# A change to a kernel

A Trainium2 kernel in raw Bass. Each change is traced through the code before it is run; then its result is given, and at the end why.

## The inputs

From the reference program:

~~~python
D_MODEL = 1024
BATCH = 1
SEQ = 1024
DEPTH = 1
CHUNK = 64
HEAD_DIM = 64
A_HEADS = 8
A_KV_HEADS = 2
A_GROUP = A_HEADS // A_KV_HEADS
WINDOW = 128
WINDOW_CHUNKS = WINDOW // CHUNK
BAND = WINDOW_CHUNKS * CHUNK
B_HEADS = 4
B_V_DIM = 2 * HEAD_DIM
Q_BLOCK = 128
A_Q = A_HEADS * HEAD_DIM
A_KV = A_KV_HEADS * HEAD_DIM
B_QK = B_HEADS * 2 * HEAD_DIM
B_V = B_HEADS * B_V_DIM
D_MIX = A_Q + B_V
D_IN = A_Q + 2 * A_KV + 2 * B_QK + B_V
SPLITS = [A_Q, A_Q + A_KV, A_Q + 2 * A_KV, A_Q + 2 * A_KV + B_QK, A_Q + 2 * A_KV + 2 * B_QK]
N_BUCKETS = 32
MAX_DISTANCE = 128
D_FF = 2816
CONV_WIDTH = 3
D_PLE = 256
NEG_INF = -1e30
EPS = 1e-6
kernel_name = 'hybrid_swa_sink_diffattn_convffn_block'
_drawn_inputs = setup_inputs
def setup_inputs(seed: int = 0) -> dict:
    key = jax.random.key(seed)
    ks = jax.random.split(key, 20)
    f32 = jnp.float32
    nrm = lambda k, shp, sc: jax.random.normal(k, shp, f32) * sc
    return {
        'x': nrm(ks[0], (BATCH, SEQ, D_MODEL), 1.0),
        'p': nrm(ks[1], (DEPTH, BATCH, SEQ, D_PLE), 1.0),
        'w_in': nrm(ks[2], (DEPTH, D_MODEL, D_IN), D_MODEL ** -0.5),
        'w_out': nrm(ks[3], (DEPTH, D_MIX, D_MODEL), D_MIX ** -0.5),
        'sinks': nrm(ks[4], (DEPTH, A_HEADS), 0.5),
        'lambda_q': nrm(ks[5], (DEPTH, 2, HEAD_DIM), 0.1),
        'lambda_k': nrm(ks[6], (DEPTH, 2, HEAD_DIM), 0.1),
        'subln_gain': 1.0 + nrm(ks[7], (DEPTH, B_V_DIM), 0.02),
        'rel_bias': nrm(ks[8], (N_BUCKETS, A_HEADS + B_HEADS), 0.5),
        'norm_mix': 1.0 + nrm(ks[9], (DEPTH, D_MODEL), 0.02),
        'norm_ffn': 1.0 + nrm(ks[10], (DEPTH, D_MODEL), 0.02),
        'norm_ple': 1.0 + nrm(ks[11], (DEPTH, D_MODEL), 0.02),
        'w_ffn_in': nrm(ks[12], (DEPTH, D_MODEL, 2 * D_FF), D_MODEL ** -0.5),
        'conv_w': nrm(ks[13], (DEPTH, CONV_WIDTH, D_FF), CONV_WIDTH ** -0.5),
        'conv_b': nrm(ks[14], (DEPTH, D_FF), 0.01),
        'w_ffn_out': nrm(ks[15], (DEPTH, D_FF, D_MODEL), D_FF ** -0.5),
        'w_ple': nrm(ks[16], (DEPTH, D_PLE, D_MODEL), D_PLE ** -0.5),
        'w_ple_gate': nrm(ks[17], (DEPTH, D_MODEL, D_MODEL), D_MODEL ** -0.5),
        'norm_final': 1.0 + nrm(ks[18], (D_MODEL,), 0.02),
    }
def setup_inputs(seed=0):
    import zlib
    import numpy as np
    out = dict(_drawn_inputs(seed))
    spreads = {}
    factors = {'sinks': 64.0,
     'subln_gain': 5.159,
     'norm_mix': 2.819,
     'norm_ffn': 4.352,
     'norm_ple': 64.0,
     'conv_b': 25.338,
     'norm_final': 8.444}
    for name, (base, spread) in spreads.items():
        noise = np.random.default_rng([zlib.crc32(name.encode()), seed]).standard_normal(out[name].shape)
        drawn = base * np.exp(spread * noise) if base else spread * noise
        out[name] = __import__('jax').numpy.asarray(drawn.astype(out[name].dtype))
    for name, factor in factors.items():
        out[name] = (out[name] * factor).astype(out[name].dtype)
    return out
~~~

## The kernel

This version passes the check below. Parts that the changes do not touch are left out, as marked.

~~~python
import math
from contextlib import ExitStack
import numpy as np
import concourse.bass as bass
from concourse import mybir
F32 = mybir.dt.float32
F32R = mybir.dt.float32r
ALU = mybir.AluOpType
ACT = mybir.ActivationFunctionType
AX = mybir.AxisListType
P = 128
D = 1024
SEQ = 1024
KD = D // P
NT = SEQ // P
CHUNK = 64
NCH = SEQ // CHUNK
HD = 64
AH, AKV, BH = 8, 2, 4
NB, MAXD = 32, 128
DFF = 2816
NF = DFF // P
DPLE = 256
KP = DPLE // P
EPS = 1e-6
LAMBDA_INIT = 0.8 - 0.6 * math.exp(-0.3 * 0)
Q_SCALE = HD ** -0.5
QA0, KA0, VA0 = 0, 512, 640
QB0, KB0, VB0 = 768, 1280, 1792
HALF = 512
REL0 = 255
NREL = 384
FAR_BUCKET = NB // 2 - 1
LOWEST = -3.0e38
HIGHEST = 3.0e38
MASKED = 1e30
SPLIT3 = ((0, 0), (0, 1), (1, 0))
def bucket_one_hot():
    rel = np.arange(NREL) - REL0
    nb = NB // 2
    n = np.abs(rel)
    exact = nb // 2
    nf = np.maximum(n, 1).astype(np.float32)
    large = exact + (np.log(nf / np.float32(exact)) / np.float32(math.log(MAXD / exact))
                     * np.float32(nb - exact)).astype(np.int32)
    large = np.minimum(large, nb - 1)
    bucket = np.where(rel > 0, nb, 0) + np.where(n < exact, n, large)
    return (bucket[None, :] == np.arange(NB)[:, None]).astype(np.float32)
def build(nc, x, p, w_in, w_out, sinks, lambda_q, lambda_k, subln_gain, rel_bias, norm_mix, norm_ffn,
# ... lines 50 to 52 left out
    early = ExitStack()
    attn = ExitStack()
    late = ExitStack()
    def sb(stack, name, shape, dt=F32):
        return stack.enter_context(nc.sbuf_tensor(name, shape, dt))
    sems = {}
    def sem(name):
        sems[name] = ctx.enter_context(nc.semaphore(name))
        return sems[name]
    first = ExitStack()
    act_t = sb(first, "act_t", [P, 2, KD, SEQ], F32R)
    first.close()
    act_f = sb(ctx, "act_f", [P, 2 * KD * SEQ])
    ident = sb(ctx, "ident", [P, P])
    cols = sb(ctx, "cols", [P, 4 * NF])
    stat = sb(ctx, "stat", [P, 64])
    ps = ctx.enter_context(nc.psum_tensor("ps", [P, 8, HALF], F32))
    psf = ps[:, :, :].rearrange("p b n -> p (b n)")
    k_a = sb(attn, "k_a", [P, 2, SEQ], F32R)
    v_a = sb(attn, "v_a", [P, 2 * NT, 2, P], F32R)
    w_raw = sb(attn, "w_raw", [P, KD, P])
    wq = sb(attn, "wq", [P, 12 * D], F32R)
    w_sl = wq[:, 0:4 * D].rearrange("p (s l k n) -> p s l k n", s=2, l=2, k=KD)
    qk = wq[:, 4 * D:12 * D].rearrange("p (s u l n) -> p s u l n", s=2, u=2, l=2)
    v_b = sb(attn, "v_b", [P, NT, BH, 2 * P], F32R)
    small = sb(attn, "small", [P, 64])
    sinkt = sb(attn, "sinkt", [P, 8])
    lamt = sb(attn, "lamt", [P, 8])
    farc = sb(attn, "farc", [P, BH])
    x_in = sb(early, "x_in", [P, 2, D])
    xs0 = sb(early, "xs0", [P, 2, D])
    g_mix = sb(early, "g_mix", [P, D])
    wv_raw = sb(early, "wv_raw", [P, 2, KD, P])
    prow = sb(early, "prow", [P, P])
    oneh = sb(early, "oneh", [NB, NREL])
    relb = sb(early, "relb", [NB, AH + BH])
    brow = sb(early, "brow", [AH + BH, NREL])
    lqk = sb(early, "lqk", [P, 4, HD])
    sink_row = sb(early, "sink_row", [P, AH])
    early.close()
    e_t = sb(attn, "e_t", [P, 2, 2, SEQ])
    a_t = sb(attn, "a_t", [P, 2, SEQ], F32R)
    bias_b = sb(attn, "bias_b", [P, BH, 2 * P])
    bias_a = sb(attn, "bias_a", [P, 2, 2, P])
    g_sub = sb(attn, "g_sub", [P, P])
    o_sb = sb(attn, "o_sb", [P, 2, P])
    o_t = sb(attn, "o_t", [P, P])
    mst = sb(attn, "mst", [P, 2, 2, P], F32R)
    attn.close()
    mst_a = a_t[:, :, HALF:2 * HALF]
    y_t = [bias_a[:, 0, 0, :], bias_a[:, 0, 1, :]]
    sq_out = bias_a[:, 1, 0, :]
    wv = wq[:, 2 * D:12 * D].rearrange("p (l k n) -> p l k n", l=2, k=KD)
    V_CUT = 3 * P
    raws = [wv_raw[:, 0], wv_raw[:, 1], w_raw[:, :, :],
            xs0[:, 1, :].rearrange("p (k n) -> p k n", k=KD), wv_raw[:, 0]]
    q_a = wq[:, 4 * D:12 * D].rearrange("p (s l c u q) -> p s l c u q", s=2, l=2, c=NCH, u=2)
    raw = sb(late, "raw", [P, 3, D])
    h = sb(late, "h", [P, NT, D])
    wbuf = sb(late, "wbuf", [P, 16 * D], F32R)
    xs = sb(late, "xs", [P, 2, D])
    g_ffn = sb(late, "g_ffn", [P, D])
    a_buf = sb(late, "a_buf", [P, D + 8])
    conv = sb(late, "conv", [P, D])
    gel = sb(late, "gel", [P, D])
    more = sb(late, "more", [P, 2 * D + HALF], F32R)
    late.close()
    other = ExitStack()
    raw_f = sb(other, "raw_f", [P, 3 * D])
    hx = sb(other, "hx", [P, NT, D], F32R)
    wbuf_f = sb(other, "wbuf_f", [P, 16 * D])
    rest_f = sb(other, "rest_f", [P, 6 * D + 8])
    more_f = sb(other, "more_f", [P, 2 * D + HALF])
    other.close()
    def bits(ap):
        return ap.bitcast(F32)
    def wo(k, part):
        if k < 2:
            return act_t[:, part, 2 + k, :]
        at = {4: (0, 1), 5: (2, 3), 6: (4, 5), 2: (11, 12), 3: (13, 14), 7: (10, 15)}[k][part] * D
        return wbuf[:, at:at + D]
    HALF_X = slice(0, HALF), slice(HALF, SEQ)
    t4x = wbuf[:, 6 * D:10 * D].rearrange("p (j n) -> p j n", j=4)
    RING = 9
    ring_at = [more[:, 0:D], more[:, D:2 * D], wbuf[:, 15 * D:16 * D]] + [
        wbuf[:, i * D:(i + 1) * D] for i in range(6)]
    def op(k):
        return ring_at[k % RING].rearrange("p (l n) -> p l n", l=2)
    def w_tile(f, gate):
        s = 2 * (f % 2) + gate
        return raw[:, s, :] if s < 3 else g_ffn[:, :]
    def w_half(f, gate, half):
        return w_tile(f, gate)[:, HALF_X[half]]
    def w_there(eng, f, gate):
        s = 2 * (f % 2) + gate
        eng.wait_ge(raw_loaded[s] if s < 3 else S.gffn_in, (48, 48, 32, 16)[s] + 16 * (f // 2 + 1))
    def blk_there(eng, q, n):
        eng.wait_ge(wv_loaded[q], (16 if q < 5 else 0) + 16 * n)
    def s_tmp(n, f):
        if f == 0 and n <= 2:
            return gel[:, HALF_X[n - 1]]
        return xs[:, (n - 1) // 2, HALF_X[(n - 1) % 2]]
    def u_buf(f):
        return wbuf_f[:, (10 + f % 2) * D:(11 + f % 2) * D]
    def su_buf(n):
        return wbuf_f[:, 12 * D + HALF * (n - 1):12 * D + HALF * n]
    p1_buf, u2_buf = wbuf_f[:, 14 * D:14 * D + HALF], wbuf_f[:, 14 * D + HALF:15 * D]
    u3_buf = more_f[:, 2 * D:2 * D + HALF]
    t_tmp = {1: conv[:, 0:HALF], 2: conv[:, HALF:D], 3: u3_buf, 4: a_buf[:, HALF + 4:D + 4]}
    bank_of = {1: 0, 2: 1, 6: 2, 7: 3, 5: 4, 4: 5, 3: 6}
    order = [(1, 0), (2, 0), (1, 1), (2, 1)] + [(n, f) for f in range(2) for n in (6, 7, 5, 4, 3)]
    order += [(n, f) for f in range(2, NF) for n in (1, 2, 6, 7, 5, 4, 3)]
    NPROD = len(order)
    nth = {o: i for i, o in enumerate(order)}
    NQ = NF // 2
    NSTEP = 7 * NQ
    NFILL = NPROD + 2 * NSTEP
    def user(k):
        return k if k < NPROD else NPROD + (k - NPROD) // 2
    def fills_after(pos):
        return [k for k in range(RING, NFILL) if user(k - RING) == pos]
    x_blk = [[act_f[:, l * KD * SEQ + k * SEQ + HALF * hf:l * KD * SEQ + k * SEQ + HALF * (hf + 1)]
              for l in range(2) for k in range(4 * kh, 4 * kh + 4)] for kh in range(2) for hf in range(2)]
    rest = x_blk[1][3:] + x_blk[2] + x_blk[3]
    misc = [conv[:, 0:HALF], conv[:, HALF:D], gel[:, 0:HALF], gel[:, HALF:D], a_buf[:, 0:HALF]]
    res = {1: x_blk[0] + x_blk[1][0:3],
           5: rest[0:NQ],
           4: rest[NQ:] + misc[0:1],
           3: [wbuf_f[:, 6 * D + HALF * i:6 * D + HALF * (i + 1)] for i in range(8)] + misc[1:4],
           2: [wbuf_f[:, 10 * D + HALF * i:10 * D + HALF * (i + 1)] for i in range(10)] + misc[4:5]}
    B_RES = (1, 3, 4, 1, 5, 2, 3)
    PROD_OF = (1, 2, 3, 6, 5, 7, 4)
    QUADS = (((0, 0), (0, 1), (1, 0), (1, 1)), ((0, 0),), ((0, 1),), ((0, 1), (1, 0), (1, 1)),
             ((0, 1), (1, 1)), ((1, 1), (1, 0)), ((1, 0),))
    added = np.cumsum([4 * len(x) for x in QUADS]).tolist()
    group_bank = ((0, 1, 2, 7), (3, 4, 5, 6))
    def wg_raw(r):
        return act_f[:, (KD + r) * SEQ:(KD + r + 1) * SEQ]
    def wp_raw(k):
        return wbuf_f[:, (6 + KP + k) * D:(7 + KP + k) * D]
    def banks(r):
        return group_bank[r % 2]
    def u_raw(s):
        return raw[:, s % 4 // 2, HALF_X[s % 2]]
    O_TILE = (0, 4, 1, 5, 2, 6, 3, 7)
    turn_no = {(1, 0): 1, (2, 0): 2, (3, 0): 3, (1, 1): 4, (4, 0): 5, (2, 1): 6, (3, 1): 7, (1, 2): 8, (4, 1): 9,
               (2, 2): 10, (3, 2): 11, (1, 3): 12, (4, 2): 13, (2, 3): 14, (3, 3): 15, (4, 3): 16}
    def turn_bank(g, j):
        return 4 if turn_no[g, j] % 2 else 6
    ut = wbuf[:, 10 * D:14 * D].rearrange("p (s l n) -> p s l n", s=2, l=2)
    pt = wbuf[:, 14 * D:15 * D].rearrange("p (s l n) -> p s l n", s=2, l=2)
    wp = wbuf[:, 6 * D:10 * D].rearrange("p (l k n) -> p l k n", l=2, k=KP)
    g_ple, g_fin = g_ffn, raw[:, 2, :]
    p_in = xs[:, 1, :].rearrange("p (s n) -> p s n", s=2)
    u_ops = nc.dram_tensor("u_ops", (7, NQ, P, HALF), F32).ap()
    h_mem = nc.dram_tensor("h_mem", (NT, P, D), F32).ap()
    names = """a_stored ident_ready cols_in cols_t onehot_in brow_t brow_ready brow_out bias_in consts_in
    consts_ready consts_scaled gain_in sq0 ms0 pow0 xs0_ready tr0 xhi0 xlo0 wv_hi wv_lo vproj vhi vlo vshift
    w_loaded w_hi w_lo unit_done unit_hi unit_lo
    a_scores a_logits a_exp a_probs a_turned a_thi a_tlo a_pv a_ohi a_olo
    b_scores b_max b_exp b_diff b_turned b_thi b_tlo b_pv b_part b_sum b_sq b_y b_yturned b_yhi b_ylo
    wo_hi wo_lo mix_c mix_45 mix_23 c_done c_added oproj h_mid sq1 ms1 pow1 xs1_ready tr1 xhi1 xlo1 gffn_in
    t_tok t3_tok op_hi op_lo prod s1 s2 s3 s4 p1_out u2 u4 tap0 c11 c12 c21 c22 conv_done gelu_done
    u_ready su u_st pad_zero t_low h_fin wp_in wg_hi wg_lo gple_in gfin_in sq2 ms2 pow2 xs2_ready tr2 xhi2 xlo2 gate_done pp_done
    sig_done gated h_new sq3 ms3 pow3 o_ready o_stored dve_self act_self pool_self""".split()
    for n in names:
        sem(n)
    S = type("S", (), sems)
    def ring(name, n):
        return [ctx.enter_context(nc.semaphore(f"{name}{k}")) for k in range(n)]
    x_loaded, wv_loaded, p_loaded = ring("x_loaded", 4), ring("wv_loaded", NF // 2), ring("p_loaded", 2)
    raw_loaded = ring("raw_loaded", 3)
    b_stored = ring("b_stored", 2)
    x_again = ring("x_again", NT)
    tiles = [[(KA0, P)]]
    for s in range(2):
        for u in range(2):
            tiles.append([(QA0 + HD * (2 * s + u), HD), (QA0 + HD * (4 + 2 * s + u), HD)])
    for hh in range(BH):
        tiles.append([(QB0 + P * hh, P)])
        tiles.append([(KB0 + P * hh, P)])
    NTILE = len(tiles)
    NUNIT = 2 * NTILE
    FIRST_UNITS = 7
    w_count = np.cumsum([16 * len(t) for t in tiles]).tolist()
    NA, NBS = 2 * NT, BH * NT
    HALVES = 2 * (NUNIT - FIRST_UNITS)
    def a_fill(n):
        return n if n < NA + 2 else None
    def b_fill(n):
        return NA + 2 + n if n < HALVES - NA - 2 else None
    def turned_with(n):
        if n % NT == 0:
            return ()
        ms = (n - 5, n - 4) if n % NT == 1 else (n - 4,)
        return tuple(m for m in ms if 0 <= m < NBS)
    def y_bank(n, m):
        at = 5 * HALF + P * ((n - 1) % NT + 1 if n <= NBS else 0) + P * (m - turned_with(n)[0])
        return psf[:, at:at + P]
    C_ROWS = 2
    C_FROM = 22
    VIA_DRAM = 2 * NT
    def c_units(n):
        if n < C_FROM:
            return ()
        if n < NBS:
            return (n - C_FROM,)
        first = NBS - C_FROM + 2 * (n - NBS)
        return tuple(c for c in (first, first + 1) if c < 2 * NT)
    def c_bank(c):
        return c % 2 if c > NBS - C_FROM else 0
    O_ROWS = (4, 5, 6, 2, 3, 7)
    WO_ORDER = (0, 1) + O_ROWS
    WO_SPLITS = {20: (0,), 21: (1,), 25: (2,), 26: (3,), NBS: (4,), NBS + 2: (5,), NBS + 3: (6,)}
    def mix_dst(m, part):
        hh, i = m // NT, m % NT
        if m < VIA_DRAM:
            return mst[:, m % 2, part, 0:P]
        return act_t[:, part, 4 + hh, i * P:(i + 1) * P]
    def e_a(n):
        return e_t[:, n % 3 // 2, n % 3 % 2, HALF:2 * HALF]
    def first_key(n, c):
        return HD if n % NT == 0 and c == 0 else 0
    def tile_dst(j, half, part):
        sl = slice(HALF * half, HALF * (half + 1))
        if j == 0:
            return k_a[:, part, sl]
        st, u = (j - 1) // 2, (j - 1) % 2
        if st < 2:
            return q_a[:, st, part, NCH // 2 * half:NCH // 2 * (half + 1), u, :]
        return qk[:, st % 2, u, part, sl]
    def unit_src(u):
        src = ps[:, unit_bank(u), :]
        return src.rearrange("p (c q) -> p c q", q=CHUNK) if 1 <= u // 2 <= 4 else src
    def unit_scale(j):
        if j == 0 or (j > 4 and j % 2 == 0):
            return None
        return Q_SCALE if j <= 4 else -Q_SCALE
    def far_view(w):
        return psf[:, HALF:5 * HALF].rearrange("p (m x) -> p m x", m=2)[:, :, 0:w]
    def unit_bank(u):
        return u % 2 if u < FIRST_UNITS else 0
    w_in_v = w_in.rearrange("(k p) n -> p k n", p=P)
    w_fi = w_ffn_in.rearrange("(k p) n -> p k n", p=P)
    def row(v, n):
        return bass.AP(v.tensor, v.offset, [[0, P], [1, n]])
    block = ctx.enter_context(nc.Block())
    @block.sync
    def _(sp):
        sp.dma_start(x_in[:, 0, :], x[0:P, :]).then_inc(x_loaded[0], 16)
        sp.dma_start(g_mix[:, :], row(norm_mix, D)).then_inc(S.gain_in, 16)
        def load_v(r):
            c = VB0 + P * r if r < 4 else VA0
            if r == 4:
                sp.wait_ge(S.wv_lo, 1)
            sp.dma_start(raws[r], w_in_v[:, :, c:c + P]).then_inc(wv_loaded[r], 16)
        load_v(0)
        load_v(1)
        load_v(2)
        load_v(3)
        sp.dma_start(x_in[:, 1, :], x[P:2 * P, :]).then_inc(x_loaded[1], 16)
        sp.dma_start(prow[0:3 * NF, :], conv_w.rearrange("c (f p) -> (c f) p", p=P)).then_inc(S.cols_in, 16)
        sp.dma_start(prow[3 * NF:4 * NF, :], conv_b.rearrange("(f p) -> f p", p=P)).then_inc(S.cols_in, 16)
        sp.dma_start(oneh[:, :], onehot).then_inc(S.onehot_in, 16)
        sp.dma_start(relb[:, :], rel_bias).then_inc(S.onehot_in, 16)
        for j in range(2):
            sp.dma_start(lqk[:, j], row(lambda_q[j], HD)).then_inc(S.consts_in, 16)
            sp.dma_start(lqk[:, 2 + j], row(lambda_k[j], HD)).then_inc(S.consts_in, 16)
        sp.dma_start(sink_row[:, :], row(sinks, AH)).then_inc(S.consts_in, 16)
        sp.dma_start(farc[:, :], row(rel_bias[FAR_BUCKET, AH:AH + BH], BH)).then_inc(S.consts_in, 16)
        load_v(4)
        def load_w(j):
            if j == 0:
                sp.wait_ge(S.wv_lo, 3)
            else:
                sp.wait_ge(S.w_lo, j)
            at = 0
            for c, n in tiles[j]:
                sp.dma_start(w_raw[:, :, at:at + n], w_in_v[:, :, c:c + n]).then_inc(S.w_loaded, 16)
                at += n
        for t in range(2, NT):
            sp.wait_ge(S.xs0_ready, t - 1)
            sp.dma_start(x_in[:, t % 2, :], x[t * P:(t + 1) * P, :]).then_inc(x_loaded[t % 2], 16)
            if t == 2:
                load_w(0)
        sp.wait_ge(S.brow_ready, 1)
        sp.dma_start(bias_rows, bass.AP(brow[:, :].tensor, brow[:, :].offset,
                                        [list(brow[:, :].ap[0]), [0, P], [1, NREL]])).then_inc(S.brow_out, 16)
        load_w(1)
        load_w(2)
        sp.wait_ge(S.xs0_ready, NT)
        sp.wait_ge(S.tr0, NT)
        sp.wait_ge(S.wv_lo, 5)
        sp.wait_ge(S.consts_ready, 1)
        sp.wait_ge(S.brow_out, 16)
        pitch = P * NREL
        for hb in range(BH):
            sp.dma_start(bias_b[:, hb, :],
                         bass.AP(bias_rows.tensor, (AH + hb) * pitch + REL0 - P, [[NREL - 1, P], [1, 2 * P]])
                         ).then_inc(S.bias_in, 16)
        for s in range(2):
            for g in range(2):
                for hh in range(2):
                    sp.dma_start(bias_a[HD * hh:HD * hh + HD, s, g, :],
                                 bass.AP(bias_rows.tensor, (4 * g + 2 * s + hh) * pitch + REL0 - HD,
                                         [[NREL - 1, HD], [1, P]])).then_inc(S.bias_in, 16)
        sp.dma_start(g_sub[:, :], row(subln_gain, P)).then_inc(S.bias_in, 16)
        sp.wait_ge(S.vlo, NT)
        sp.wait_ge(S.vhi, NT)
        sp.dma_start(bits(v_a[HD:P, NT:2 * NT]), bits(v_a[0:HD, 0:NT])).then_inc(S.vshift, 16)
        sp.dma_start(bits(v_a[0:HD, NT + 1:2 * NT]), bits(v_a[HD:P, 0:NT - 1])).then_inc(S.vshift, 16)
        for j in range(3, 6):
            load_w(j)
        for n in range(NA):
            sp.wait_ge(S.a_olo, n + 1)
            sp.dma_start(mix_a[n], bits(mst_a[0:HD])).then_inc(S.a_stored, 16)
            if n % 4 == 0:
                load_w(6 + n // 4)
            if n == NA - 1:
                load_w(10)
        def mix_a_back(kt, done):
            g, st = kt // 2, kt % 2
            for l in range(2):
                for e in range(2):
                    at = P * (2 * g + e)
                    sp.dma_start(bits(act_t[HD * e:HD * e + HD, l, kt, :]).rearrange("d (t q) -> d t q", q=P),
                                 mix_a[st * NT:(st + 1) * NT, :, l, at:at + P].rearrange("t d q -> d t q")
                                 ).then_inc(done, 16)
        def mix_b_back(hh, done):
            for l in range(2):
                sp.dma_start(bits(act_t[:, l, 4 + hh, :]).rearrange("d (i q) -> d i q", q=P),
                             mix_b[hh * NT:(hh + 1) * NT, :, l, :].rearrange("i d q -> d i q")).then_inc(done, 16)
        def residual(t):
            sp.dma_start(h[:, t, :], x[t * P:(t + 1) * P, :]).then_inc(x_again[t], 16)
        def load_wo(j):
            k = WO_ORDER[j]
            if j >= 3:
                sp.wait_ge(S.wo_lo, j - 2)
            sp.dma_start(raw[:, j % 3, :], w_out[k * P:(k + 1) * P, :]).then_inc(raw_loaded[j % 3], 16)
        for n in range(VIA_DRAM):
            sp.wait_ge(S.b_ylo, n + 1)
            sp.dma_start(mix_b[n], bits(mst[:, n % 2])).then_inc(b_stored[n % 2], 16)
            if n in (0, 4):
                load_w(11 + n // 4)
            if n == 10:
                sp.wait_ge(S.a_pv, NA)
                sp.wait_ge(S.a_stored, 16 * NA)
                for j in range(3):
                    load_wo(j)
        sp.wait_ge(S.unit_done, NUNIT)
        mix_a_back(0, S.mix_c)
        mix_a_back(1, S.mix_c)
        sp.wait_ge(S.w_lo, NTILE)
        residual(0)
        residual(1)
        sp.wait_ge(b_stored[0], 16 * (VIA_DRAM // 2))
        sp.wait_ge(b_stored[1], 16 * (VIA_DRAM // 2))
        mix_b_back(0, S.mix_45)
        mix_b_back(1, S.mix_45)
        for t in range(2, NT):
            residual(t)
        for j in range(3, KD):
            load_wo(j)
            if j == 5:
                sp.wait_ge(S.c_done, 2 * NT)
                mix_a_back(2, S.mix_23)
                mix_a_back(3, S.mix_23)
        sp.dma_start(g_ffn[:, :], row(norm_ffn, D)).then_inc(S.gffn_in, 16)
        def load_a(f):
            if f >= 2:
                sp.wait_ge(S.s4, f - 1)
                sp.wait_ge(S.s3, f - 1)
            sp.dma_start(w_tile(f, 0).rearrange("p (k n) -> p k n", k=KD), w_fi[:, :, f * P:(f + 1) * P]
                         ).then_inc(raw_loaded[2 * (f % 2)], 16)
        def load_g(f):
            if f >= 2:
                sp.wait_ge(S.s1, f - 1)
                sp.wait_ge(S.op_lo, nth[4, f - 2] + 1)
            sp.dma_start(w_tile(f, 1).rearrange("p (k n) -> p k n", k=KD), w_fi[:, :, DFF + f * P:DFF + (f + 1) * P]
                         ).then_inc(S.gffn_in if f % 2 else raw_loaded[1], 16)
        def store_u(f):
            q = f // 2
            sp.wait_ge(S.u_ready, f + 1)
            if f % 2 == 0:
                if q >= 1:
                    sp.wait_ge(S.u_st, 112 * q)
                sp.dma_start(u_ops[0, q], u_buf(f)[:, 0:HALF]).then_inc(S.u_st, 16)
            else:
                sp.wait_ge(S.u_st, 112 * q + 16)
                sp.dma_start(u_ops[1, q], u_buf(f)[:, 0:HALF]).then_inc(S.u_st, 16)
                sp.dma_start(u_ops[6, q], u_buf(f)[:, HALF:SEQ]).then_inc(S.u_st, 16)
                sp.wait_ge(S.su, 4 * q + 1)
                sp.dma_start(u_ops[5, q], su_buf(3)).then_inc(S.u_st, 16)
                sp.wait_ge(S.su, 4 * q + 2)
                sp.dma_start(u_ops[4, q], su_buf(1)).then_inc(S.u_st, 16)
                sp.wait_ge(S.su, 4 * q + 3)
                sp.dma_start(u_ops[3, q], su_buf(2)).then_inc(S.u_st, 16)
                sp.wait_ge(S.su, 4 * q + 4)
                sp.dma_start(u_ops[2, q], su_buf(4)).then_inc(S.u_st, 16)
        sp.wait_ge(S.wo_lo, KD)
        load_a(0)
        load_g(0)
        load_a(1)
        for i in range(NT):
            sp.wait_ge(S.h_mid, i + 1)
            sp.dma_start(h_mem[O_TILE[i]], h[:, O_TILE[i], :]).then_inc(x_again[O_TILE[i]], 16)
        sp.wait_ge(S.xs1_ready, NT)
        load_g(1)
        for f in range(2, NF):
# ... lines 462 to 465 left out
        def load_u(s):
            r, q = s // NQ, s % NQ
            if s >= 4:
                sp.wait_ge(S.op_lo, NPROD + 2 * (s - 4) + 1)
            sp.wait_ge(S.u_st, 112 * q + (16 if r == 0 else 112))
            sp.dma_start(u_raw(s), u_ops[r, q]).then_inc(x_loaded[s % 4], 16)
        def load_b(n, q):
            if n >= 3:
                blk_there(sp, q, n - 2)
            f = 2 * q + (n >= 3)
            half = n % 2 if n <= 2 else n - 3
            sp.dma_start(res[n][q], w_ffn_out[f * P:(f + 1) * P, HALF * (1 - half if n <= 2 else half):
                                              HALF * (2 - half if n <= 2 else half + 1)]).then_inc(wv_loaded[q], 16)
        def load_h(t):
            sp.dma_start(h[:, t, :], h_mem[t]).then_inc(x_again[t], 16)
# ... lines 481 to 552 left out
    def _(pool):
# ... lines 554 to 558 left out
        def power(src, dst, ready, done, n):
            pool.wait_ge(ready, n + 1)
            nc.gpsimd.tensor_tensor(dst, src, stat[:, 63:64], ALU.pow).then_inc(done, 1)
# ... lines 562 to 564 left out
        def link(ins):
            chain[0] += 1
            ins.then_inc(S.pool_self, 1)
            pool.wait_ge(S.pool_self, chain[0])
        for n in range(NBS):
            o, st = o_t[:, :], 16 + 3 * (n % 2)
            pool.wait_ge(S.b_part, n + 1)
# ... lines 572 to 583 left out
        def minus(dst, a, b, done):
            nc.gpsimd.tensor_tensor(dst, a, b, ALU.subtract).then_inc(done, 1)
        def plus(dst, a, b, done):
            nc.gpsimd.tensor_tensor(dst, a, b, ALU.add).then_inc(done, 1)
        def s1(f):
            w_there(pool, f, 1)
            if f == 0:
                pool.wait_ge(S.oproj, 1)
            if f == 1:
                pool.wait_ge(S.tr1, turn_no[2, 3])
                pool.wait_ge(S.t_tok, 4)
            if f >= 2:
                pool.wait_ge(S.op_lo, nth[5, f - 1] + 1)
            plus(s_tmp(1, f), w_half(f, 1, 0), w_half(f, 1, 1), S.s1)
        def s3(f):
            w_there(pool, f, 0)
            if f == 0:
                pool.wait_ge(S.tr1, turn_no[2, 3])
                pool.wait_ge(S.t_tok, 4)
                pool.wait_ge(S.t3_tok, 4)
            else:
                pool.wait_ge(S.op_lo, nth[7, f - 1] + 1)
            minus(s_tmp(3, f), w_half(f, 0, 0), w_half(f, 1, 0), S.s3)
# ... lines 607 to 667 left out
    def _(act):
        def copy(dst, src, done, scale=1.0):
            nc.scalar.activation(dst, src, ACT.Copy, scale=scale).then_inc(done, 1)
        def square(src, junk, acc, done):
            nc.scalar.activation(junk, src, ACT.Square, accum_out=acc).then_inc(done, 1)
        def split_v(r):
            act.wait_ge(wv_loaded[r], 16)
            copy(wv[:, 0, :, P * r:P * r + P], raws[r], S.wv_hi)
        def split_w(j):
            act.wait_ge(S.w_loaded, w_count[j])
            if j == 1:
                act.wait_ge(S.vproj, NT)
            if j >= 2:
                act.wait_ge(S.unit_done, 2 * (j - 1))
            copy(w_sl[:, j % 2, 0], w_raw[:, :, :], S.w_hi)
# ... lines 683 to 713 left out
        def unit_hi(u):
            j, half = u // 2, u % 2
            act.wait_ge(S.unit_done, u + 1)
            copy(tile_dst(j, half, 0), unit_src(u), S.unit_hi, unit_scale(j) or 1.0)
# ... lines 718 to 725 left out
        def after_unit(u):
            if u % 2 == 1 and next_w[0] < NTILE:
                split_w(next_w[0])
                next_w[0] += 1
        def b_exps(n):
            pr, w = n % 2, P * (n % NT + 1)
            o = 32 + 16 * pr
            if n >= 2:
                act.wait_ge(S.b_diff, n - 1)
                act.wait_ge(S.b_turned, n - 1)
            for m in range(2):
                at = HALF * (1 + 2 * m)
                act.wait_ge(S.b_max, 2 * n + m + 1)
                nc.scalar.activation(e_t[:, pr, m, 0:w], psf[:, at:at + w], ACT.Exp, scale=-1.0,
                                     bias=small[:, o + 2 + m:o + 3 + m],
                                     accum_out=small[:, o + 8 + m:o + 9 + m]).then_inc(S.b_exp, 1)
        def wo_hi(x):
            act.wait_ge(raw_loaded[x % 3], 16 * (x // 3 + 1))
            if x == 0:
                act.wait_ge(S.unit_done, NUNIT)
            if x == 2:
                act.wait_ge(S.b_scores, 2 * (NBS - NT))
            if x == 4:
                act.wait_ge(S.b_scores, 2 * NBS)
            if x == 5:
                act.wait_ge(S.b_pv, NBS)
            copy(wo(WO_ORDER[x], 0), raw[:, x % 3, :], S.wo_hi)
        def fill_hi(part):
            if part is not None and part % 2 == 1:
                unit_hi(FIRST_UNITS + part // 2)
                after_unit(FIRST_UNITS + part // 2)
# ... lines 757 to 779 left out
        def pending_w(n):
            part = b_fill(n - 1) if n >= 1 else None
            if part is not None and part % 2 == 1:
                after_unit(FIRST_UNITS + part // 2)
        for n in range(NBS + 5):
            if 2 <= n <= NBS + 1:
                act.wait_ge(S.b_turned, n - 1)
            for m in turned_with(n - 1):
# ... lines 788 to 792 left out
                copy(mix_dst(m, 0), y_bank(n - 1, m), S.b_yhi)
            if 2 <= n <= NBS + 1:
                m = n - 2
                w = P * (m % NT + 1)
# ... lines 797 to 801 left out
                copy(a_t[:, 0, 0:w], psf[:, 5 * HALF:5 * HALF + w], S.b_thi)
            if 3 <= n <= NBS + 2:
                m = n - 3
                act.wait_ge(S.b_pv, m + 1)
# ... lines 806 to 811 left out
            pending_w(n)
            if 2 <= n < NBS:
                b_exps(n)
            part = b_fill(n)
            if part is not None and part % 2 == 1:
                unit_hi(FIRST_UNITS + part // 2)
            if 3 <= n <= NBS + 2:
                m = n - 3
                act.wait_ge(S.b_sum, m + 1)
# ... lines 821 to 898 left out
        def pos(n, f):
            act.wait_ge(S.prod, nth[n, f] + 1)
        def fill(n, f):
            for k in fills_after(nth[n, f]):
                op_hi(k)
        def p1_out(f):
            pos(1, f)
            if f >= 1:
                act.wait_ge(S.u2, f)
                act.wait_ge(S.c11, f)
            copy(p1_buf, ps[:, bank_of[1], :], S.p1_out)
        def tap0(f):
            act.wait_ge(S.c12, f + 1)
            nc.scalar.activation(conv[:, :], a_buf[:, 0:SEQ], ACT.Identity, scale=cols[:, f:f + 1],
                                 bias=cols[:, f + 3 * NF:f + 3 * NF + 1]).then_inc(S.tap0, 1)
        def gelu(f):
            act.wait_ge(S.conv_done, f + 1)
            if f >= 1:
                act.wait_ge(S.u_ready, f)
            nc.scalar.activation(gel[:, :], conv[:, :], ACT.Gelu).then_inc(S.gelu_done, 1)
# ... lines 919 to 956 left out
        def wg_split(r):
            if r == 0:
                act.wait_ge(S.t_low, 4 * NQ)
            blk_there(act, r, 5)
            copy(act_t[:, 0, r, :], wg_raw(r), S.wg_hi)
        def wp_split(k):
            act.wait_ge(S.wp_in, 16 * KP)
            act.wait_ge(S.prod, NPROD + NSTEP)
            copy(wp[:, 0, k, :], wp_raw(k), S.wg_hi)
        def ple_norm(t):
            act.wait_ge(S.h_fin, added[3] + t + 1 if t < 4 else added[5] + t - 3)
            if t >= 1:
                act.wait_ge(S.tr2, t)
            square(h[:, t, :], xs[:, 0, :], stat[:, 56 + t % 2:57 + t % 2], S.sq2)
        def ple_hi(t):
            act.wait_ge(S.tr2, t + 1)
            if t >= 2:
                act.wait_ge(S.pp_done, t - 1)
            b = 3 if t < 2 else 0
            nc.scalar.activation(ut[:, t % 2, 0, :], ps[:, b:b + 2, :].rearrange("p b n -> p (b n)"), ACT.Copy)
            copy(pt[:, t % 2, 0, :], ps[:, 5 if t < 2 else 2, 0:DPLE], S.xhi2)
# ... lines 978 to 1010 left out
    def _(dve):
        self_n = [0]
        def link(ins):
            self_n[0] += 1
            ins.then_inc(S.dve_self, 1)
            dve.wait_ge(S.dve_self, self_n[0])
        def low(dst, src, hi, done, scale=None):
            if scale is None:
                ins = nc.vector.tensor_tensor(dst, src, hi.bitcast(F32), ALU.subtract)
            else:
                ins = nc.vector.scalar_tensor_tensor(out=dst, in0=src, scalar=scale, in1=hi.bitcast(F32),
                                                     op0=ALU.mult, op1=ALU.subtract)
            if done is not None:
                ins.then_inc(done, 1)
            return ins
        def mean_eps(src, dst, width, done):
            nc.vector.tensor_scalar(dst, src, 1.0 / width, EPS, ALU.mult, ALU.add).then_inc(done, 1)
        def split_v(r):
            dve.wait_ge(S.wv_hi, r + 1)
            dst = wv[:, :, :, P * r:P * r + P]
            low(dst[:, 1], raws[r], dst[:, 0], S.wv_lo)
        def split_w(j):
            dve.wait_ge(S.w_hi, j + 1)
            low(w_sl[:, j % 2, 1], w_raw[:, :, :], w_sl[:, j % 2, 0], S.w_lo)
# ... lines 1035 to 1079 left out
        def unit_lo(u):
            j, half = u // 2, u % 2
            dve.wait_ge(S.unit_hi, u + 1)
            low(tile_dst(j, half, 1), unit_src(u), tile_dst(j, half, 0), S.unit_lo,
                unit_scale(j))
# ... lines 1085 to 1090 left out
        def after_unit(u):
            if u % 2 == 1 and next_w[0] < NTILE:
                split_w(next_w[0])
                next_w[0] += 1
# ... lines 1095 to 1135 left out
        def wo_low(x):
            dve.wait_ge(S.wo_hi, x + 1)
            low(wo(WO_ORDER[x], 1), raw[:, x % 3, :], wo(WO_ORDER[x], 0), S.wo_lo)
        def c_add(c):
            sl = slice(HALF * (c % 2), HALF * (c % 2 + 1))
            dve.wait_ge(x_again[c // 2], 16)
            dve.wait_ge(S.c_done, c + 1)
            nc.vector.tensor_tensor(h[:, c // 2, sl], ps[:, c_bank(c), :], h[:, c // 2, sl], ALU.add).then_inc(S.c_added, 1)
        def fill_lo(part):
            if part is not None and part % 2 == 1:
                unit_lo(FIRST_UNITS + part // 2)
                after_unit(FIRST_UNITS + part // 2)
# ... lines 1148 to 1194 left out
        def pending_w(n):
            part = b_fill(n - 1) if n >= 1 else None
            if part is not None and part % 2 == 1:
                after_unit(FIRST_UNITS + part // 2)
        for n in range(NBS + 5):
            if 2 <= n <= NBS:
                b_diffs(n - 1)
            if 2 <= n <= NBS + 1:
                m = n - 2
                w = P * (m % NT + 1)
                dve.wait_ge(S.b_thi, m + 1)
                low(a_t[:, 1, 0:w], psf[:, 5 * HALF:5 * HALF + w], a_t[:, 0, 0:w], S.b_tlo)
            for m in turned_with(n - 1):
                dve.wait_ge(S.b_yhi, turned_with(n - 1)[-1] + 1)
                low(mix_dst(m, 1), y_bank(n - 1, m), mix_dst(m, 0), S.b_ylo)
            if 2 <= n < NBS:
                b_logits(n)
            pending_w(n)
# ... lines 1213 to 1219 left out
        def minus(dst, a, b):
            return nc.vector.tensor_tensor(dst, a, b, ALU.subtract)
        def s2(f):
            dve.wait_ge(S.s1, f + 1)
            w_there(dve, f, 0)
            minus(s_tmp(2, f), s_tmp(1, f), w_half(f, 0, 0)).then_inc(S.s2, 1)
        def s4(f):
            if f == 0:
                dve.wait_ge(S.tr1, turn_no[2, 3])
                dve.wait_ge(S.t3_tok, 4)
            dve.wait_ge(S.s2, f + 1)
            minus(s_tmp(4, f), w_half(f, 0, 1), s_tmp(2, f)).then_inc(S.s4, 1)
# ... lines 1232 to 1247 left out
        def x_lo(g, j):
            dve.wait_ge(S.xhi1, turn_no[g, j])
            b = turn_bank(g, j)
            src = ps[:, b:b + 2, :]
            if g <= 2:
                sl = slice((j + 4 * (g - 1)) * P, (j + 4 * (g - 1) + 1) * P)
                low(act_t[:, 1, :, sl], src.rearrange("p b (k n) -> p (b k) n", k=4), act_t[:, 0, :, sl], S.xlo1)
            elif g == 3:
                dst = hx[:, :, :].rearrange("p (u j) n -> p u j n", u=2)[:, :, j, :]
                low(dst[:, :, HALF:D], src, dst[:, :, 0:HALF], S.xlo1)
            else:
                low(t4x[:, j, HALF:D], ps[:, b, :], t4x[:, j, 0:HALF], S.xlo1)
# ... lines 1260 to 1290 left out
        def pos(n, f):
            dve.wait_ge(S.prod, nth[n, f] + 1)
        def fill(n, f):
            for k in fills_after(nth[n, f]):
                op_lo(k)
        def c11(f):
            pos(2, f)
            dve.wait_ge(S.p1_out, f + 1)
            if f >= 1:
                dve.wait_ge(S.conv_done, f)
            nc.vector.tensor_tensor(a_buf[:, 2:2 + HALF], ps[:, bank_of[2], :], p1_buf, ALU.add).then_inc(S.c11, 1)
        def u2(f):
            pos(6, f)
            dve.wait_ge(S.p1_out, f + 1)
            nc.vector.tensor_tensor(u2_buf, ps[:, bank_of[6], :], p1_buf, ALU.add).then_inc(S.u2, 1)
        def u3(f):
            pos(7, f)
            dve.wait_ge(S.u2, f + 1)
            if f >= 1:
                dve.wait_ge(S.c21, f)
            link(nc.vector.tensor_tensor(u3_buf, ps[:, bank_of[7], :], u2_buf, ALU.add))
        def u4_c22(f):
            q = f // 2
            pos(5, f)
            nc.vector.tensor_tensor(u2_buf, ps[:, bank_of[5], :], u2_buf, ALU.add).then_inc(S.u4, 1)
            if q >= 1:
                dve.wait_ge(S.su, 4 * q - 2)
                if f % 2 == 1:
                    dve.wait_ge(S.u_st, 112 * q)
            nc.vector.tensor_tensor(u_buf(f)[:, HALF:SEQ], ps[:, bank_of[5], :], u3_buf, ALU.add).then_inc(S.c22, 1)
        def c21(f):
            q = f // 2
            pos(4, f)
            if q >= 1:
                if f % 2 == 0:
                    dve.wait_ge(S.su, 4 * q - 1)
                else:
                    dve.wait_ge(S.su, 4 * q)
                dve.wait_ge(S.u_st, 112 * q)
            nc.vector.tensor_tensor(u_buf(f)[:, 0:HALF], ps[:, bank_of[4], :], u3_buf, ALU.add).then_inc(S.c21, 1)
        def c12(f):
            pos(3, f)
            dve.wait_ge(S.u4, f + 1)
            if f >= 1:
                dve.wait_ge(S.conv_done, f)
            nc.vector.tensor_tensor(a_buf[:, 2 + HALF:2 + SEQ], ps[:, bank_of[3], :], u2_buf, ALU.add).then_inc(S.c12, 1)
        def taps(f):
            def tap(n):
                return cols[:, f + NF * n:f + NF * n + 1]
            dve.wait_ge(S.tap0, f + 1)
            link(nc.vector.scalar_tensor_tensor(out=conv[:, :], in0=a_buf[:, 1:1 + SEQ], scalar=tap(1), in1=conv[:, :],
                                                op0=ALU.mult, op1=ALU.add))
            nc.vector.scalar_tensor_tensor(out=conv[:, :], in0=a_buf[:, 2:2 + SEQ], scalar=tap(2), in1=conv[:, :],
                                           op0=ALU.mult, op1=ALU.add).then_inc(S.conv_done, 1)
        def gated(f):
            dve.wait_ge(S.gelu_done, f + 1)
            dve.wait_ge(S.c21, f + 1)
            nc.vector.tensor_tensor(u_buf(f), u_buf(f), gel[:, :], ALU.mult).then_inc(S.u_ready, 1)
# ... lines 1349 to 1400 left out
        def h_adds(r, i0, i1):
            for i in range(i0, min(i1, 4 * len(QUADS[r]))):
                m, n = QUADS[r][i // 4]
                t = 4 * m + i % 4
                dve.wait_ge(S.prod, NPROD + NQ * (r + 1))
                if r == 0:
                    dve.wait_ge(x_again[t], 48)
                nc.vector.tensor_tensor(h[:, t, HALF_X[n]], ps[:, banks(r)[i % 4], :], h[:, t, HALF_X[n]], ALU.add
                                        ).then_inc(S.h_fin, 1)
        def ple_norm(t):
            dve.wait_ge(S.sq2, t + 1)
            mean_eps(stat[:, 56 + t % 2:57 + t % 2], stat[:, 20 + t:21 + t], D, S.ms2)
            dve.wait_ge(S.pow2, t + 1)
            if t == 0:
                dve.wait_ge(S.gple_in, 16)
            nc.vector.scalar_tensor_tensor(out=xs[:, 0, :], in0=h[:, t, :], scalar=stat[:, 28 + t:29 + t],
                                           in1=g_ple[:, :], op0=ALU.mult, op1=ALU.mult).then_inc(S.xs2_ready, 1)
        def ple_lo(t):
            dve.wait_ge(S.xhi2, t + 1)
            b = 3 if t < 2 else 0
            low(ut[:, t % 2, 1, :], ps[:, b:b + 2, :].rearrange("p b n -> p (b n)"), ut[:, t % 2, 0, :], None)
            low(pt[:, t % 2, 1, :], ps[:, 5 if t < 2 else 2, 0:DPLE], pt[:, t % 2, 0, :], S.xlo2)
# ... lines 1423 to 1474 left out
    def _(pe):
        def mm(dst, lhs, rhs, start, stop):
            return nc.tensor.matmul(dst, lhs, rhs, start=start, stop=stop)
# ... lines 1478 to 1482 left out
        def turn8(src, bank, done):
            for k in range(KD):
                ins = nc.tensor.transpose(psf[:, bank * HALF + k * P:bank * HALF + (k + 1) * P],
                                          src[:, k * P:(k + 1) * P], ident[:, :])
            ins.then_inc(done, 1)
# ... lines 1488 to 1527 left out
        def c_unit(c):
            t, half = c // 2, c % 2
            if c == 0:
                pe.wait_ge(S.wo_lo, C_ROWS)
                pe.wait_ge(S.mix_c, 16 * 4 * C_ROWS)
                pe.wait_ge(S.unit_lo, NUNIT)
            elif c == NBS - C_FROM + 1:
                pe.wait_ge(S.b_exp, 2 * NBS)
            else:
                pe.wait_ge(S.c_added, c - 1 if c_bank(c - 1) != c_bank(c) else c)
# ... lines 1538 to 1542 left out
        def a_out(m, g, c):
            return ps[0:HD, 6 + m % 2, 2 * P * g:2 * P * (g + 1)].rearrange("d (e c q) -> d e c q", e=2, c=2)[:, :, c, :]
# ... lines 1545 to 1567 left out
        for n in range(NA + 3):
# ... lines 1569 to 1613 left out
            if a_fill(n) is not None:
                unit(FIRST_UNITS + a_fill(n) // 2, a_fill(n) % 2)
        for n in range(NBS + 4):
            if 2 <= n < NBS:
                b_score(n)
            if b_fill(n) is not None:
                unit(FIRST_UNITS + b_fill(n) // 2, b_fill(n) % 2)
            for c in c_units(n):
                c_unit(c)
            if 2 <= n <= NBS + 1:
                pe.wait_ge(S.b_tlo, n - 1)
            for y in turned_with(n - 1):
                pe.wait_ge(S.b_ylo, y + 1)
            for y in turned_with(n):
                pe.wait_ge(S.b_y, y + 1)
                nc.tensor.transpose(y_bank(n, y), y_t[y % 2], ident[:, :]).then_inc(S.b_yturned, 1)
            if 1 <= n <= NBS:
                m = n - 1
                nk = m % NT + 1
# ... lines 1633 to 1636 left out
                ins.then_inc(S.b_turned, 1)
            if 2 <= n <= NBS + 1:
                m = n - 2
                hb, nk = m // NT, m % NT + 1
# ... lines 1641 to 1649 left out
        pe.wait_ge(S.c_added, 2 * NT)
        pe.wait_ge(S.b_ylo, NBS)
        pe.wait_ge(S.mix_45, 16 * 4)
        def oproj(i, rows):
# ... lines 1654 to 1666 left out
        def turn4(src, bank):
            for k in range(4):
                ins = nc.tensor.transpose(ps[:, bank, k * P:(k + 1) * P], src[:, k * P:(k + 1) * P], ident[:, :])
            return ins
# ... lines 1671 to 1717 left out
        def product(n, f, x):
            i = nth[n, f]
            pe.wait_ge(S.op_lo, i + 1)
            dst = ps[:, bank_of[n], :]
            if n in (4, 6, 7):
                dst = dst.rearrange("p (j n) -> p j n", j=4)
            for k in range(4):
                for z, (a, b) in enumerate(SPLIT3):
                    ins = mm(dst, op(i)[:, a, k * P:(k + 1) * P], x[b][k], k == 0 and z == 0,
                             k == 3 and z == 2)
            ins.then_inc(S.prod, 1)
        def p1(f):
            if f >= 1:
                pe.wait_ge(S.p1_out, f)
            product(1, f, x_b11)
        def p2(f):
            if f >= 1:
                pe.wait_ge(S.c11, f)
            product(2, f, x_b21)
        def p6(f):
            if f >= 1:
                pe.wait_ge(S.u2, f)
            product(6, f, x_t2)
        def p7(f):
            if f >= 1:
                pe.wait_ge(S.u4, f)
            product(7, f, x_t3)
        def p5(f):
            if f >= 1:
                pe.wait_ge(S.c22, f)
            product(5, f, x_t1)
        def p4(f):
            if f >= 1:
                pe.wait_ge(S.c21, f)
            product(4, f, x_t4)
        def p3(f):
            if f >= 1:
                pe.wait_ge(S.c12, f)
            product(3, f, x_b22)
# ... lines 1757 to 1802 left out
        def ple_turn(t):
            pe.wait_ge(S.xs2_ready, t + 1)
            pe.wait_ge(p_loaded[t % 2], 16 * (t // 2 + 1))
            if t >= 1:
                pe.wait_ge(S.xlo2, t)
            for k in range(KP):
                nc.tensor.transpose(ps[:, 5 if t < 2 else 2, k * P:(k + 1) * P], p_in[:, t % 2, k * P:(k + 1) * P],
                                    ident[:, :])
            turn8(xs[:, 0, :], 3 if t < 2 else 0, S.tr2)
# ... lines 1812 to 1850 left out
_INS = ['x', 'p', 'w_in', 'w_out', 'sinks', 'lambda_q', 'lambda_k', 'subln_gain', 'rel_bias', 'norm_mix',
        'norm_ffn', 'norm_ple', 'w_ffn_in', 'conv_w', 'conv_b', 'w_ffn_out', 'w_ple', 'w_ple_gate', 'norm_final']
def kernel(**inputs):
# ... lines 1854 to 1857 left out
    for name in _INS:
# ... lines 1859 to 1864 left out
        args.append(nc.dram_tensor(f"in_{name}", a.shape, F32, kind="ExternalInput").ap())
    oh = bucket_one_hot()
    arrays["in_onehot"] = oh
    args.append(nc.dram_tensor("in_onehot", oh.shape, F32, kind="ExternalInput").ap())
    args.append(nc.dram_tensor("out_0", (SEQ, D), F32, kind="ExternalOutput").ap())
    args.append(nc.dram_tensor("bias_rows", (AH + BH, P, NREL), F32).ap())
    args.append(nc.dram_tensor("mix_a", (2 * NT, HD, 2, HALF), F32).ap())
    args.append(nc.dram_tensor("mix_b", (BH * NT, P, 2, P), F32).ap())
# ... lines 1873 to 1876 left out
~~~

## The check

Each version is built for the chip and then run in the instruction-level simulator with its race detector on. The run must end, and the outputs must be finite and agree with the reference within bounds. A version can fail by a data race, a semaphore race, a deadlock, NaN or inf, wrong values, a read of memory that it has not written, or a refusal by the build. The simulator fills memory that was never written with NaN and refuses most reads of bytes that still belong to an earlier tile.

## Change 1, to the kernel above

~~~diff
--- before.py
+++ after.py
@@ -250,15 +250,15 @@
         at = 5 * HALF + P * ((n - 1) % NT + 1 if n <= NBS else 0) + P * (m - turned_with(n)[0])
         return psf[:, at:at + P]
     C_ROWS = 2
-    C_FROM = 22
+    C_FROM = NBS - 1
     VIA_DRAM = 2 * NT
     def c_units(n):
         if n < C_FROM:
             return ()
         if n < NBS:
             return (n - C_FROM,)
-        first = NBS - C_FROM + 2 * (n - NBS)
-        return tuple(c for c in (first, first + 1) if c < 2 * NT)
+        first = NBS - C_FROM + 5 * (n - NBS)
+        return tuple(c for c in range(first, first + 5) if c < 2 * NT)
     def c_bank(c):
         return c % 2 if c > NBS - C_FROM else 0
     O_ROWS = (4, 5, 6, 2, 3, 7)
~~~

### Trace

1. Hunk one: `C_FROM` goes from 22 to `NBS - 1`. With `BH = 4` and `NT = 8`, `NBS` is 32 and `C_FROM` is 31. Hunk two: after `n >= NBS`, `c_units(n)` gives up to five units instead of two. Both touch every reader of `C_FROM` and `c_units`: `c_bank` (PSUM banks 0 and 1), the middle branch of `c_unit`, and the semaphores `c_done`, `c_added` and `b_exp`.

2. Are all 16 units still issued once? n = 31 gives (0,). n = 32: first = 32 - 31 + 0 = 1, giving 1..5. n = 33: first = 6, giving 6..10. n = 34: first = 11, giving 11..15. n = 35: first = 16, filtered out by `c < 2 * NT`. The PE loop runs `range(NBS + 4)`, n up to 35. Sixteen units, each once, and `c_done` reaches 16 at n = 34, so SP's `sp.wait_ge(S.c_done, 2 * NT)` can be met. The old schedule also ended at n = 34 (10,11 / 12,13 / 14,15).

3. Banks now: `c % 2 if c > NBS - C_FROM else 0`, where `NBS - C_FROM` is 1. So c = 0 and 1 use bank 0, c = 2 uses bank 0 (2 % 2), c = 3 uses bank 1, c = 4 bank 0, and so on. Under the old constant the threshold was 10: c = 0..10 in bank 0 and c = 11 in bank 1.

4. Waits in `c_unit`. c = 0: `wo_lo` 2, `mix_c` 128, `unit_lo` `NUNIT`. c = 1: else branch, c_bank(0) equals c_bank(1), so `c_added >= 1`, which covers the read of unit 0. c = 2: `elif c == NBS - C_FROM + 1` is c == 2, so only `pe.wait_ge(S.b_exp, 2 * NBS)`. No `c_added` wait runs for it.

5. Old middle case for comparison: c = 11 took this branch and moved into bank 1, while unit 10 lay in bank 0. The bank was different from its predecessor's, and bank 1 only had to be free of the scores, which `b_exp` 64 gives. The new special unit is even, so it stays in bank 0, where unit 1 has just been written.

6. Does `b_exp >= 64` imply that unit 1 was read? The 64th increment comes from `b_exps(31)` on ACT, whose printed waits are `b_diff`, `b_turned` and `b_max`. None follows `c_done` 2. The reader is `c_add(1)` on DVE: `dve.wait_ge(S.c_done, c + 1)`, then `tensor_tensor(h[...], ps[:, c_bank(c), :], ...)`, then `c_added`. It can start only after unit 1's matmuls end. Nothing in b_exp 64 depends on that.

7. Could another PE wait stand between unit 1 and unit 2? Both are in the n = 32 tuple, and `for c in c_units(n): c_unit(c)` calls them back to back. The `b_tlo` and `b_ylo` waits come after the loop. The matmul part of `c_unit` (lines 1538 to 1542) is left out; the printed branches hold the admission waits. So unit 2's matmuls write bank 0 while DVE may still have to read or be reading unit 1. The Trainium skill's PSUM page says that a TensorE write and a VectorE read on one bank and quadrant must be semaphore-guarded; that guard is absent here.

8. c = 3: c_bank(2) = 0, c_bank(3) = 1, so `c_added >= 2`. That waits for unit 1's read, but only after unit 2 was issued. Bank 1's score reads are covered by the earlier b_exp 64 in PE order. c = 4 waits for 3, covering unit 2's read; c = 5 waits for 4, covering unit 3; later units alternate the same way. Only the pair 1, 2 is open.

9. Can the larger batches lock PE and DVE? Unit 3 at n = 32 needs `c_add(1)` in DVE's same trip. DVE's printed work before it needs `b_thi` 31 and `b_yhi` 28, fed by PE trip 31 (`b_turned` 31 and the transpose of y 27), not by the rest of PE trip 32. The place of the `c_add` calls is in left-out lines 1213 to 1219, so it is not settled fully, but the printed lines show no cycle.

10. The conflict in bank 0 between unit 2's matmuls and `c_add(1)` is present on every schedule as a missing order, and the race detector meets it at n = 32, before any output comparison. A lock remains only a possibility in unseen lines. The forecast is a data race in PSUM bank 0.

Verdict before the run: it fails with a data race (chance of passing: 3 in 100).

### Result

The version failed with a data race.

~~~text
PsumBankConflict: PSUM bank conflict (core 0): DVE READ(ps) and the earlier PE WRITE(ps) both use PSUM bank 0, partitions 0-31, and nothing orders them: the earlier instruction is PE instruction #2250 and engine DVE is only synchronized with PE instructions through #2244.
Prior Instruction I-9611 :  PE Matmult out=[dt.float32@ps_set:[[4096, 128], [1, 512]]] in=[dt.float32r@act_t_set+3072:[[16384, 128], [1, 512]], dt.float32r@act_t_set+9344:[[16384, 128], [1, 128]]] start_tensor_calc=False stop_tensor_calc=True tile_size=(128, 128) tile_position=(0, 0)  update:S[c_done]++1
Current Instruction I-5110 : DVE TensorTensor wait:S[c_done]>=2 out=[dt.float32@h_set+512:[[8192, 128], [1, 512]]] in=[dt.float32@ps_set:[[4096, 128], [1, 512]], dt.float32@h_set+512:[[8192, 128], [1, 512]]] op=AluOpType.add  update:S[c_added]++1
~~~

## Trying a fix

Step 6 of the trace found it. PE #2250 closes unit 2 (`act_t` offset 9344 is token tile 1), while DVE's `S[c_done]>=2` read is `c_add(1)`, ordered only through #2244. The repair is to give the `b_exp` branch the `c_added` guard too; no other printed branch that needs it lacks it.

~~~diff
--- before.py
+++ after.py
@@ -1532,7 +1532,7 @@
                 pe.wait_ge(S.mix_c, 16 * 4 * C_ROWS)
                 pe.wait_ge(S.unit_lo, NUNIT)
-            elif c == NBS - C_FROM + 1:
-                pe.wait_ge(S.b_exp, 2 * NBS)
             else:
+                if c == NBS - C_FROM + 1:
+                    pe.wait_ge(S.b_exp, 2 * NBS)
                 pe.wait_ge(S.c_added, c - 1 if c_bank(c - 1) != c_bank(c) else c)
             for k in range(C_ROWS):
~~~

Unit 2 now waits for `c_added >= 2`, so `c_add(1)` has read bank 0 before PE overwrites it; `b_exp` still frees bank 1 for unit 3. Counts do not change. The risk is a deadlock if left-out lines place `c_add` a trip later, but unit 3 already needed the same count in that trip. Likely `c_add` runs in the trip of its unit, which the printed DVE waits permit, so a pass is expected. Chance of passing: 84 in 100.

The patched version passed the check.

The pass confirms that the `c_added` wait orders unit 2 after `c_add(1)`, and that the larger batches do not lock, which the forecast had left to unseen lines; the patched version was not run on a chip. The patch cures the fault and keeps both edits of the change. The branch for `c == 0` has no `c_added` wait either, but needs none, since no unit comes before it. No other printed place needs mending.

## Why change 1 failed

The rule in `c_bank` and the exception in `c_unit` fit together only when `NBS - C_FROM` is even. The special unit then has an odd number and moves to bank 1, away from its predecessor, so `b_exp` alone was enough for it. The original 22 gave 10, with unit 10 in bank 0 and special unit 11 in bank 1. An odd difference leaves both in bank 0.

The same order is missing on a chip, though the version was not run on one. The Trainium skill's PSUM page says a TensorE write colliding with a VectorE read on one bank and quadrant raises `PSUM_COLLISION`, and unit 2 may also overwrite sums that DVE has not read.

The trace in hindsight. The forecast was right, and the cause was the true one. Steps 3 to 7 decided it, and they hold. Steps 7 and 9 rested partly on left-out code: the body of `c_unit` and the place of the `c_add` calls. The message settles the first doubt, since no hidden wait ordered the pair. The patched version settles the second: it issues units 1 to 5 in trip 32, as the change does, and ran to the end without a lock.

To carry over. When a change moves the index at which PSUM banks start to alternate, recompute the bank of the unit that skips the usual wait and of its predecessor: if they are equal, the predecessor's read must be guarded by some other wait.
